# A change to a kernel

A Trainium2 kernel in Tile. Each change is traced through the code before it is run; then its result is given, and at the end why.

## The inputs

From the reference program:

~~~python
D_MODEL = 1024
BATCH = 1
SEQ = 512
DEPTH = 2
GRID_W = 64
CTX_LEN = 256
N_MOD = 6
N_BRANCH = 3
NORM_EPS = 1e-6
RNN_WIDTH = D_MODEL
RNN_BLOCKS = 16
RNN_BLOCK = RNN_WIDTH // RNN_BLOCKS
RNN_CONV = 4
RNN_PAD = (2, 1)
RNN_C = 8.0
ATTN_HEADS = 8
HEAD_DIM = 64
ATTN_WIDTH = ATTN_HEADS * 2 * HEAD_DIM
ROPE_PAIRS_AXIS = HEAD_DIM // 4
ROPE_BASE = 10000.0
Q_BLOCK = 128
CONV_WIDTH = D_MODEL
CONV_K = 31
CONV_PAD = ((CONV_K - 1) // 2, (CONV_K - 1) // 2)
D_FF = -(-8 * D_MODEL // (3 * 256)) * 256
OFF_RX = 0
OFF_K = OFF_RX + RNN_WIDTH
OFF_V = OFF_K + ATTN_WIDTH
CTX_COLS = OFF_V + ATTN_WIDTH
OFF_RG = CTX_COLS
OFF_Q = OFF_RG + RNN_WIDTH
OFF_CV = OFF_Q + ATTN_WIDTH
OFF_CG = OFF_CV + CONV_WIDTH
OFF_G = OFF_CG + CONV_WIDTH
IN_COLS = OFF_G + N_BRANCH * D_MODEL
kernel_name = 'hybrid_rglru_diffattn_conformer_dit'
~~~

The reference program's inputs, by name, type and shape:

~~~text
x: float32 [1, 512, 1024]
c: float32 [1, 1024]
ctx: float32 [1, 256, 1024]
c_ctx: float32 [1024]
w_mod: float32 [2, 1024, 6144]
b_mod: float32 [2, 6144]
g_norm1: float32 [2, 1024]
g_norm2: float32 [2, 1024]
w_in: float32 [2, 1024, 10240]
b_in: float32 [2, 10240]
rnn_conv_w: float32 [2, 4, 1024]
rnn_conv_b: float32 [2, 1024]
rnn_w_a: float32 [2, 2, 16, 64, 64]
rnn_b_a: float32 [2, 2, 1024]
rnn_w_x: float32 [2, 2, 16, 64, 64]
rnn_b_x: float32 [2, 2, 1024]
rnn_lambda: float32 [2, 2, 1024]
w_rnn_o: float32 [2, 1024, 1024]
lambda_qk: float32 [2, 4, 64]
g_subln: float32 [2, 128]
w_attn_o: float32 [2, 1024, 1024]
conv_dw_w: float32 [2, 31, 1024]
conv_dw_b: float32 [2, 1024]
conv_ln_g: float32 [2, 1024]
conv_ln_b: float32 [2, 1024]
w_conv_o: float32 [2, 1024, 1024]
w_out: float32 [2, 1024, 1024]
w_ffn_in: float32 [2, 1024, 5632]
w_ffn_out: float32 [2, 2816, 1024]
g_final: float32 [1024]
~~~

## The kernel

This version passes the check below. Parts that the changes do not touch are left out, as marked.

~~~python
import math
from contextlib import ExitStack
import concourse.bass as bass
import concourse.tile as tile
from concourse import bass_utils, mybir
from concourse.masks import make_identity
from concourse._compat import with_exitstack
F32 = mybir.dt.float32
F32R = mybir.dt.float32r
AF = mybir.ActivationFunctionType
ALU = mybir.AluOpType
AX = mybir.AxisListType
PSUM = bass.MemoryType.PSUM
DRAM = bass.MemoryType.DRAM
P = 128
D = 1024
NB = D // P
S = 512
C = 256
TA = S + C
SEG = [(0, S), (S, C)]
DEPTH = 2
EPS = 1e-6
DFF = 2816
CK = 31
O_RX, O_K, O_V, O_RG, O_Q, O_CV, O_CG, O_G = [i * D for i in range(8)]
PG1, PG2, PBIN, PCB, PDB, PGF = 0, 8, 16, 96, 104, 112
PCW, PBA, PBX, PLM, PLG, PLB, PSL = 128, 160, 176, 192, 208, 216, 224
# ... lines 29 to 34 stand in the diff
                       w_in, b_in, rnn_conv_w, rnn_conv_b, rnn_w_a, rnn_b_a, rnn_w_x, rnn_b_x, rnn_lambda, w_rnn_o,
                       lambda_qk, g_subln, w_attn_o, conv_dw_w, conv_dw_b, conv_ln_g, conv_ln_b, w_conv_o,
                       w_out, w_ffn_in, w_ffn_out, g_final, rope_c, rope_s, out, dbg=None):
    nc = tc.nc
    act, vec, pe, sy, gp = nc.scalar, nc.vector, nc.tensor, nc.sync, nc.gpsimd
    dbg = dbg or {}
    cp = ctx.enter_context(tc.tile_pool(name="cp", bufs=1))
    up = ctx.enter_context(tc.tile_pool(name="up", bufs=16))
    ap = ctx.enter_context(tc.tile_pool(name="ap", bufs=16))
    tp = ctx.enter_context(tc.tile_pool(name="tp", bufs=20))
    wp = ctx.enter_context(tc.tile_pool(name="wp", bufs=2))
    sp = ctx.enter_context(tc.tile_pool(name="sp", bufs=24))
    pp = ctx.enter_context(tc.tile_pool(name="pp", bufs=2, space=PSUM))
    dp = ctx.enter_context(tc.tile_pool(name="dp", bufs=1, space=DRAM))
    def ut():
        return up.tile([P, TA], F32R, tag="u", name="u")
    def at(dt=F32R):
        return ap.tile([P, TA], dt, tag="a", name="a")
    def tt(dt=F32):
        return tp.tile([P, 813], dt, tag="t", name="t")
    def ttr():
        return tt(F32R)
    def st(n=8):
        return sp.tile([P, 8], F32, tag="s", name="s")
    turn = [0]
    def sq():
        return pp.tile([P, 1024], F32, tag="sq", name="sq", bufs=2)
    def big():
        turn[0] = 0 if attn[0] else (turn[0] + 1) % 3
        return sq() if turn[0] else pp.tile([P, 1024], F32, tag="big", name="big", bufs=1)
    attn = [False]
    def small():
        return pp.tile([P, 512], F32, tag="small", name="small", bufs=2)
    def raw():
        return wp.tile([P, 1024], F32, tag="raw", name="raw", bufs=3)
    ident = cp.tile([P, P], F32, tag="ident", name="ident")
    make_identity(nc, ident)
    ones = cp.tile([P, P], F32, tag="ones", name="ones")
    gp.memset(ones, 1.0)
    meanv = cp.tile([P, 1], F32, tag="meanv", name="meanv")
    gp.memset(meanv, 1.0 / (32 * D))
    nmeanv = cp.tile([P, 1], F32, tag="nmeanv", name="nmeanv")
    gp.memset(nmeanv, -1.0 / (32 * D))
    epsv = cp.tile([P, 1], F32, tag="epsv", name="epsv")
# ... lines 79 to 81 left out
    gws = [cp.tile([P, 4, P], F32, tag=f"gw{i}", name=f"gw{i}") for i in range(2)]
# ... lines 83 to 85 left out
    thg = [[dp.tile([P, TA], F32, tag=f"thg{r}_{j}", name=f"thg{r}_{j}") for j in range(NB)] for r in range(3)]
    vsp = [dp.tile([P, TA], F32, tag=f"vsp{j}", name=f"vsp{j}") for j in range(NB)]
    part = [dp.tile([P, TA], F32, tag=f"part{j}", name=f"part{j}") for j in range(NB)]
# ... lines 89 to 98 left out
    def load_params(l):
# ... lines 100 to 125 left out
        ps = big()
# ... lines 127 to 134 left out
        r.sl = cp.tile([P, 1], F32, tag=f"sl{l}", name=f"sl{l}")
# ... lines 136 to 141 left out
        act.activation(w, ab, AF.Exp, scale=-1.0)
# ... lines 143 to 151 left out
        vec.scalar_tensor_tensor(q, q, 1.0, z, op0=ALU.add, op1=ALU.mult)
        vec.tensor_scalar(w, lm, -1.0, 0.0, op0=ALU.mult, op1=ALU.max)
        vec.scalar_tensor_tensor(q, q, 2.0, w, op0=ALU.mult, op1=ALU.add)
        r.c2 = cp.tile([P, 16], F32, tag=f"c2{l}", name=f"c2{l}")
        r.c4 = cp.tile([P, 16], F32, tag=f"c4{l}", name=f"c4{l}")
# ... lines 157 to 170 left out
        r.A = [cp.tile([P, 8, 2], F32, tag=f"A{l}{i}", name=f"A{l}{i}") for i in range(2)]
        return r
    def mod_steps(l, r, ch):
        ps = small()
# ... lines 175 to 181 left out
        ev = tt()
# ... lines 183 to 187 left out
        src = ps2[:, 0:256].rearrange("p (h q r) -> p h q r", h=2, q=4)
# ... lines 189 to 205 left out
    def drain(g):
        while True:
            try:
                next(g)
            except StopIteration as e:
                return e.value
    def wload(w, r0, nk, c0):
        rt = raw()
        n = nk * P
        sy.dma_start(rt[:, 0:n].rearrange("p (k c) -> p k c", c=P),
                     w[r0:r0 + n, c0:c0 + P].rearrange("(k p) c -> p k c", p=P))
        return rt
    def wsplit(rt, nk, later=None):
        n = nk * P
        hi = wp.tile([P, 1024], F32R, tag="whi", name="whi")
        lo = wp.tile([P, 1024], F32R, tag="wlo", name="wlo")
        act.copy(hi[:, 0:n], rt[:, 0:n])
        if later is None:
            vec.tensor_sub(lo[:, 0:n], rt[:, 0:n], hi[:, 0:n].bitcast(F32))
        else:
            later.append(lambda: vec.tensor_sub(lo[:, 0:n], rt[:, 0:n], hi[:, 0:n].bitcast(F32)))
        return hi, lo
    def kstep(ps, x, hi, lo, k, nk, segs):
        ws = slice(k * P, (k + 1) * P)
# ... lines 230 to 234 left out
    def gemm_steps(xs, w, r0, c0, segs):
        nk = len(xs)
        with tc.high_priority():
            hi, lo = wsplit(wload(w, r0, nk, c0), nk)
        ps = big()
        for k in range(nk):
            kstep(ps, xs[k], hi, lo, k, nk, segs)
            if k % 2 == 1 and k < nk - 1:
                yield 1
        tick()
        return ps
    def gemm(*args):
        return drain(gemm_steps(*args))
    def split(src, T, pool_tile, bias=0.0, scale=1.0):
        hi, lo = pool_tile(), pool_tile()
        if not isinstance(bias, float):
            act.activation(hi[:, 0:T], src, AF.Identity, bias=bias, scale=1.0)
            vec.scalar_tensor_tensor(lo[:, 0:T], src, bias, hi[:, 0:T].bitcast(F32), op0=ALU.add, op1=ALU.subtract)
        elif isinstance(scale, float) and scale == 1.0:
            act.copy(hi[:, 0:T], src)
            vec.tensor_sub(lo[:, 0:T], src, hi[:, 0:T].bitcast(F32))
        else:
            act.activation(hi[:, 0:T], src, AF.Identity, bias=0.0, scale=scale)
            vec.scalar_tensor_tensor(lo[:, 0:T], src, scale, hi[:, 0:T].bitcast(F32), op0=ALU.mult, op1=ALU.subtract)
        return hi, lo
    def colsum(fn, T, coef):
        segs = [s for s in SEG if s[0] < T]
        acc = big()
        for j in range(NB):
            b = fn(j)
            q = 32 * (j % 4)
            for s0, n in segs:
                pe.matmul(acc[q:q + 32, s0:s0 + n], ones[:, 0:32], b[:, s0:s0 + n], start=(j < 4), stop=(j >= 4))
        ev = tt()
        act.copy(ev[:, 0:T], acc[:, 0:T])
        ps = small()
        for b in range(T // P):
            pe.matmul(ps[:, b:b + 1], ev[:, b * P:(b + 1) * P], coef, start=True, stop=True)
        return ps[:, 0:T // P]
    def bcast(cols, T):
        ps = big()
        for b in range(T // P):
            dg = sp.tile([P, P], F32, tag="dg", name="dg", bufs=3)
            vec.tensor_scalar_mul(dg, ident, cols[:, b:b + 1])
            pe.matmul(ps[:, b * P:(b + 1) * P], ones, dg, start=True, stop=True)
        return ps
    def rstd_of(fn, T):
        ms = colsum(fn, T, meanv)
        n = T // P
        r = st()
        act.activation(r[:, 0:n], ms, AF.Sqrt, bias=epsv)
        r2 = st()
        vec.reciprocal(r2[:, 0:n], r[:, 0:n])
        return bcast(r2, T)
    def square(src, T):
        sq = tt()
        act.activation(sq[:, 0:T], src, AF.Square)
        return sq
    def norm_mod(h, T, r, i, segs):
        rs = rstd_of(lambda j: square(h[j][:, 0:T], T), T)
# ... lines 295 to 310 left out
    for tb in range(6):
        xr = raw()
# ... lines 313 to 323 left out
    drain(mod_steps(0, prm[0], 0))
    drain(mod_steps(0, prm[0], 1))
    sy.dma_start(cosT, rope_c)
    sy.dma_start(sinT, rope_s)
    for l in range(DEPTH):
        r = prm[l]
        co = l < DEPTH - 1
        T = TA if co else S
        segs = SEG if co else SEG[:1]
        def pb(off, b):
            i = PBIN + off // P + b
            return r.p[:, i:i + 1]
        def dump(name, ts, n):
            if name in dbg and l == dbg["l"]:
                for j, t in enumerate(ts):
                    o = t
                    if isinstance(t, tuple):
                        o = tt()
                        vec.tensor_add(o[:, 0:n], t[0][:, 0:n].bitcast(F32), t[1][:, 0:n].bitcast(F32))
                    sy.dma_start(dbg[name][j * P:(j + 1) * P, 0:n], o[:, 0:n])
        u = norm_mod(h, TA, r, 0, SEG)
        dump("u", u, TA)
        def gate_block(br, b):
            g = gemm(u, w_in[l], 0, O_G + br * D + b * P, segs)
            gs = tt()
            act.activation(gs[:, 0:T], g[:, 0:T], AF.Tanh, bias=pb(O_G + br * D, b), scale=0.5)
            sy.dma_start(thg[br][b][:, 0:T], gs[:, 0:T])
        def value_block(hd):
            v = gemm(u, w_in[l], 0, O_V + hd * P, SEG)
            vs = tt()
            act.activation(vs[:, 0:TA], v[:, 0:TA], AF.Identity, bias=pb(O_V, hd), scale=1.0)
            vt = big()
            for kb in range(6):
                pe.transpose(vt[:, kb * P:(kb + 1) * P], vs[:, kb * P:(kb + 1) * P], ident)
            vtm = tt()
            act.copy(vtm[:, 0:TA], vt[:, 0:TA])
            sy.dma_start(vsp[hd], vtm[:, 0:TA])
# ... lines 361 to 367 stand in the diff
                    f = q.pop(0)
                    f[0](*f[1:])
        if l == 0:
            background.extend(mod_steps(0, r, ch) for ch in (GA1, SH2, SC2, GA2))
        z = []
        for b in range(NB):
            cv = gemm(u, w_in[l], 0, O_CV + b * P, segs)
            cg = gemm(u, w_in[l], 0, O_CG + b * P, segs)
            cvs, th, zp = tt(), tt(), tt()
            act.activation(cvs[:, 0:T], cv[:, 0:T], AF.Identity, bias=pb(O_CV, b), scale=1.0)
            act.activation(th[:, 0:T], cg[:, 0:T], AF.Tanh, bias=pb(O_CG, b), scale=0.5)
            gp.memset(zp[:, 0:15], 0.0)
            gp.memset(zp[:, 527:542], 0.0)
            if co:
                gp.memset(zp[:, 798:813], 0.0)
            for s0, n in segs:
                d0 = 15 if s0 == 0 else 542
                vec.scalar_tensor_tensor(zp[:, d0:d0 + n], th[:, s0:s0 + n], 1.0, cvs[:, s0:s0 + n],
                                         op0=ALU.add, op1=ALU.mult)
            W = 783 if co else 512
            acc = tt()
            vec.tensor_scalar(acc[:, 0:W], zp[:, 0:W], r.p[:, PDW + b:PDW + b + 1], r.p[:, PDB + b:PDB + b + 1],
                              op0=ALU.mult, op1=ALU.add)
            for k in range(1, CK - 1):
                i = PDW + k * 8 + b
                vec.scalar_tensor_tensor(acc[:, 0:W], zp[:, k:k + W], r.p[:, i:i + 1], acc[:, 0:W],
                                         op0=ALU.mult, op1=ALU.add)
            k = CK - 1
            i = PDW + k * 8 + b
            zc = at(F32)
            for s0, n in segs:
                d0 = 0 if s0 == 0 else 527
# ... lines 400 to 516 stand in the diff
                _, stage, f = todo.pop(0)
                f()
                n -= 1
        def rope_split(hd, t, n):
            sw, hi, lo = tt(), ttr(), ttr()
            def swap(q):
                act.copy(sw[32 * q:32 * q + 32, 0:S], t[32 * (q ^ 1):32 * (q ^ 1) + 32, 0:S])
            todo.extend((hd, s, f) for s, f in [
                (0, lambda: swap(0)), (0, lambda: swap(1)), (0, lambda: swap(2)), (0, lambda: swap(3)),
                (1, lambda: vec.tensor_mul(t[:, 0:S], t[:, 0:S], cosT)),
                (1, lambda: vec.tensor_mul(sw[:, 0:S], sw[:, 0:S], sinT)),
                (1, lambda: vec.tensor_add(t[:, 0:S], t[:, 0:S], sw[:, 0:S])),
                (2, lambda: act.copy(hi[:, 0:n], t[:, 0:n])),
                (3, lambda: vec.tensor_sub(lo[:, 0:n], t[:, 0:n], hi[:, 0:n].bitcast(F32)))])
            return hi, lo
        def q_job(hd):
            def done(ps):
                qs = tt()
                act.activation(qs[:, 0:T], ps[:, 0:T], AF.Identity, bias=pb(O_Q, hd), scale=0.125)
                heads[hd] = [rope_split(hd, qs, T)]
            return u, w_in[l], 0, O_Q + hd * P, segs, None, done
        def k_job(hd):
            def done(ps):
                ks = tt()
# ... lines 541 to 586 stand in the diff
                        load(i + 3)
                    if k == 4 and los:
                        los.pop()()
                    if k == nk - 1:
                        done(ps)
                    yield 1
        def scores(hd, qt):
            qhl, khl = heads[hd][0:2]
            ksegs = SEG if qt < 4 else SEG[1:]
            k0 = ksegs[0][0]
            kw = TA - k0
            sps = [sq(), sq()]
            qsl = slice(qt * P, (qt + 1) * P)
            for s0, n in ksegs:
                for i, (qq, kk) in enumerate(((0, 0), (0, 1), (1, 0))):
                    for m in range(2):
                        mr = slice(64 * m, 64 * m + 64)
                        pe.matmul(sps[m][:, s0:s0 + n], qhl[qq][mr, qsl], khl[kk][mr, s0:s0 + n],
                                  start=(i == 0), stop=(i == 2))
            mx, sm, f = st(), st(), st()
            es = [tt(), tt()]
            def expo(m):
                act.activation(es[m][:, 0:kw], sps[m][:, k0:TA], AF.Exp, bias=mx[:, m:m + 1],
                               accum_out=sm[:, m:m + 1])
            def combine():
                vec.reciprocal(f[:, 0:2], sm[:, 0:2])
                vec.scalar_tensor_tensor(f[:, 2:3], f[:, 1:2], sm[:, 0:1], r.nl, op0=ALU.mult, op1=ALU.mult)
                vec.scalar_tensor_tensor(es[0][:, 0:kw], es[1][:, 0:kw], f[:, 2:3], es[0][:, 0:kw],
                                         op0=ALU.mult, op1=ALU.add)
# ... lines 616 to 630 left out
        def mix(hd, qt, wt, f, kw):
            vtm, osb, ssq = heads[hd][2:5]
            nk = kw // P
# ... lines 634 to 640 left out
            jk = sp.tile([P, P], F32, tag="dg", name="jk", bufs=3)
            act.activation(jk, oq, AF.Square, accum_out=ssq[:, qt:qt + 1])
        def head_norm(hd):
            osb, ssq = heads[hd][3:5]
            ms2, rr, t1 = st(), st(), st()
            ss = slice(0, nq)
            def one():
                vec.tensor_scalar(ms2[:, ss], ssq[:, ss], 1.0 / P, EPS, op0=ALU.mult, op1=ALU.add)
            def two():
                act.activation(rr[:, ss], ms2[:, ss], AF.Ln)
                act.activation(rr[:, ss], rr[:, ss], AF.Exp, scale=-0.5)
            def three():
                vec.tensor_mul(t1[:, ss], rr[:, ss], rr[:, ss])
                vec.scalar_tensor_tensor(t1[:, ss], t1[:, ss], -0.5, ms2[:, ss], op0=ALU.mult, op1=ALU.mult)
                vec.scalar_tensor_tensor(rr[:, ss], t1[:, ss], 1.5, rr[:, ss], op0=ALU.add, op1=ALU.mult)
                for qt in range(nq):
                    oq = osb[:, qt * P:(qt + 1) * P]
                    gp.tensor_scalar_mul(oq, oq, rr[:, qt:qt + 1])
            return [one, two, three, lambda: head_out(hd)]
        def head_out(hd):
            osb = heads[hd][3]
            hi, lo = at(), at()
            for g0, gn in ((0, 4), (4, 2)):
                if g0 >= nq:
                    break
                ot = small()
                for i in range(gn):
                    pe.transpose(ot[:, i * P:(i + 1) * P], osb[:, (g0 + i) * P:(g0 + i + 1) * P], ident)
                sl = slice(g0 * P, (g0 + gn) * P)
                act.activation(hi[:, sl], ot[:, 0:gn * P], AF.Identity, bias=0.0, scale=r.sl)
                vec.scalar_tensor_tensor(lo[:, sl], ot[:, 0:gn * P], r.sl, hi[:, sl].bitcast(F32),
# ... lines 672 to 684 stand in the diff
                share *= 5
# ... lines 686 to 692 stand in the diff
            nonlocal done_steps
            while done_steps + 0.5 < n and next(side, None) is not None:
# ... lines 695 to 705 stand in the diff
                    hd, qt = it
                    if qt == 0:
                        while len(heads.get(hd, ())) < 2:
                            fill_to(done_steps + 1)
                        while todo and todo[0][0] <= hd:
                            flush(1)
                        vtm = tt()
                        sy.dma_start(vtm[:, 0:TA], vsp[hd])
                        heads[hd] += [vtm, tt(), st()]
                    if i in (0, 1):
                        act.preload_act_table_set("natural_log_exp_and_others")
                    w, f, kw, expo1, combine = scores(hd, qt)
                    cur = (it, w, f, kw)
                    flush(2)
                fill_to(due[i][0])
                if before is None:
                    expo1()
                    combine()
                else:
# ... lines 725 to 749 stand in the diff
                ss = slice(s0, s0 + n)
                vec.scalar_tensor_tensor(dst[:, ss], ps[:, ss], r.mod[:, ga * 8 + j, v:v + 1], old[:, ss],
                                         op0=ALU.mult, op1=ALU.add)
        h = []
        for j in range(NB):
            hj = tt()
            sy.dma_start(hj[:, 0:T], hres[j][:, 0:T])
            ps = gemm(ms, w_out[l], 0, j * P, segs)
            resid(hj, ps, hj, GA1, j)
            h.append(hj)
        dump("h1", h, T)
        u = norm_mod(h, T, r, 1, segs)
        parts = [(0, 8), (8, 7), (15, 7)]
        if l == 0:
            prm.append(load_params(1))
            background.extend(mod_steps(1, prm[1], ch) for ch in range(6))
        def ffn_in(f):
            g = gemm(u, w_ffn_in[l], 0, f * P, segs)
            p = gemm(u, w_ffn_in[l], 0, DFF + f * P, segs)
            s = tt()
            act.activation(s[:, 0:T], g[:, 0:T], AF.Silu)
            vec.tensor_mul(s[:, 0:T], p[:, 0:T], s[:, 0:T])
            return s
        pend = []
        for pi, (f0, fn) in enumerate(parts):
            fs = [split(s[:, 0:T], T, at) for s in pend]
            for f in range(f0 + len(pend), f0 + fn):
                fs.append(split(ffn_in(f)[:, 0:T], T, at))
# ... lines 778 to 786 left out
    rs = rstd_of(lambda j: square(h[j][:, 0:S], S), S)
# ... lines 788 to 791 left out
        ps = small()
# ... lines 793 to 811 left out
def kernel(**inputs):
# ... lines 813 to 820 left out
    for name in _INS + ['rope_c', 'rope_s']:
        a = _np.ascontiguousarray(consts[name] if name in consts else inputs[name])
        arrays[f"in_{name}_dram"] = a
        args.append(nc.dram_tensor(f"in_{name}_dram", a.shape, _mybir.dt.from_np(a.dtype), kind="ExternalInput").ap())
    for i, (shape, dtype) in enumerate(_OUTS):
        dt = _mybir.dt.from_np(_np.dtype(dtype))
        args.append(nc.dram_tensor(f"out_{i}_dram", shape, dt, kind="ExternalOutput").ap())
# ... lines 828 to 832 left out
~~~

## The check

Each version is built for the chip and then run in the instruction-level simulator with its race detector on. The run must end, and the outputs must be finite and agree with the reference within bounds. A version can fail by a data race, a semaphore race, a deadlock, NaN or inf, wrong values, a read of memory that it has not written, or a refusal by the build. The simulator fills memory that was never written with NaN and refuses most reads of bytes that still belong to an earlier tile. Tile gives a tile its slot at its first write; tiles of one tag take their slots in the order in which the code first writes them, while other ready work may be reordered; a deadlock over slots is found when the kernel is built. The race detector takes semaphore waits and drains, with what follows from them, as order. Queue order serves between TensorE's matmuls and transposes, except in the row-tile case below; on another engine it does not order a compute instruction's write after an earlier compute instruction's read, whatever the distance. It also counts as data races, when nothing orders them, two engines on one PSUM bank and 32-partition quadrant, reads included; two matmuls from different row tiles of one tiling mode into one bank and quadrant; and two Pool instructions in which different Q7 cores both read or both write the same 16 partitions, the cores being counted from each operand's start partition. A wait on an engine's compute instruction covers its earlier compute instructions. Most reads of SBUF or PSUM bytes last written under another tensor's name are refused, padding included.

## Change 1, to the kernel above

~~~diff
--- before.py
+++ after.py
@@ -29,6 +29,9 @@
 PDW, PBM = 256, 512
 NP = 560
 LEAD = 12
+FILL = [[3, 3, 3, 3, 3, 3, 2, 2, 4, 2], [3, 3, 3, 3, 3, 3, 2, 2, 4, 2]]
+FILL_RNN = [[0, 0, 0, 1, 1, 1, 1, 0], [0, 0, 0, 1, 1, 1, 1, 0]]
+GELU = math.sqrt(2.0 / math.pi)
 SH1, SC1, GA1, SH2, SC2, GA2 = range(6)
 @with_exitstack
 def kernel_body(ctx: ExitStack, tc: tile.TileContext, x, c, ctxt, c_ctx, w_mod, b_mod, g_norm1, g_norm2,
@@ -361,7 +364,7 @@
         fill = []
         for b in range(NB):
             fill += [(value_block, b), (gate_block, 2, b), (gate_block, 0, b)]
-        fill_a = [(gate_block, 1, b) for b in range(NB)]
+        fill += [(gate_block, 1, b) for b in range(NB)]
         def filler(q, n=1):
             for _ in range(n):
                 if q:
@@ -400,117 +403,251 @@
                 vec.scalar_tensor_tensor(zc[:, s0:s0 + n], zp[:, d0 + k:d0 + k + n], r.p[:, i:i + 1],
                                          acc[:, d0:d0 + n], op0=ALU.mult, op1=ALU.add)
             z.append(zc)
-            filler(fill, 3 if b < 4 else 2)
-        def layer_norm():
-            mu = colsum(lambda j: z[j], T, nmeanv)
+            filler(fill, FILL[l][b])
+        ac, ar, aa, ms, held = [], [], [], [], []
+        early, late, heads, todo = [], [], {}, []
+        nq = T // P
+        def wide():
+            return pp.tile([P, 1024], F32, tag="big", name="big", bufs=1)
+        def norm_lane():
             n = T // P
-            mc = st()
-            act.copy(mc[:, 0:n], mu)
-            mb = bcast(mc, T)
+            acc, ev, mc, rs = [], [], st(), st()
+            def add(j, src):
+                q = 32 * (j % 4)
+                if j == 0:
+                    acc.append(wide())
+                for s0, w in segs:
+                    pe.matmul(acc[-1][q:q + 32, s0:s0 + w], ones[:, 0:32], src[:, s0:s0 + w],
+                              start=(j < 4), stop=(j >= 4))
+            def evac():
+                ev.append(tt())
+                act.copy(ev[-1][:, 0:T], acc[-1][:, 0:T])
+            def turn(coef):
+                acc.append(small())
+                for b in range(n):
+                    pe.matmul(acc[-1][:, b:b + 1], ev[-1][:, b * P:(b + 1) * P], coef, start=True, stop=True)
+            def mean():
+                act.copy(mc[:, 0:n], acc[-1][:, 0:n])
+            def spread(cols):
+                acc.append(wide())
+                for b in range(n):
+                    dg = sp.tile([P, P], F32, tag="dg", name="dg", bufs=3)
+                    vec.tensor_scalar_mul(dg, ident, cols[:, b:b + 1])
+                    pe.matmul(acc[-1][:, b * P:(b + 1) * P], ones, dg, start=True, stop=True)
+            sqs = {}
+            def center(j):
+                vec.tensor_add(z[j][:, 0:T], z[j][:, 0:T], acc[-1][:, 0:T])
+            def square_(j):
+                sqs[j] = tt()
+                act.activation(sqs[j][:, 0:T], z[j][:, 0:T], AF.Square)
+            def root():
+                act.activation(rs[:, 0:n], acc[-1][:, 0:n], AF.Sqrt, bias=epsv)
+                vec.reciprocal(rs[:, 0:n], rs[:, 0:n])
+            n1 = {}
+            def silu(j):
+                n1[j] = tt()
+                vec.tensor_mul(n1[j][:, 0:T], z[j][:, 0:T], acc[-1][:, 0:T])
+                act.activation(n1[j][:, 0:T], n1[j][:, 0:T], AF.Silu, bias=r.p[:, PLB + j:PLB + j + 1],
+                               scale=r.p[:, PLG + j:PLG + j + 1])
+            def parts(j):
+                ac.append(split(n1.pop(j)[:, 0:T], T, at))
+            head = [lambda j=j: add(j, z[j]) for j in range(NB - 1)]
+            tail = [lambda: add(NB - 1, z[NB - 1]), None, evac, None, lambda: turn(nmeanv), None, mean, None,
+                    lambda: spread(mc), None]
+            tail += [lambda j=j: center(j) for j in range(NB)]
+            for j in range(NB + 2):
+                if j < NB:
+                    tail.append(lambda j=j: square_(j))
+                if j > 1:
+                    tail.append(lambda j=j: add(j - 2, sqs.pop(j - 2)))
+            tail += [None, evac, None, lambda: turn(meanv), None, root, None, None, None, lambda: spread(rs), None]
             for j in range(NB):
-                vec.tensor_add(z[j][:, 0:T], z[j][:, 0:T], mb[:, 0:T])
-            rs = rstd_of(lambda j: square(z[j][:, 0:T], T), T)
+                tail += [lambda j=j: silu(j), lambda j=j: parts(j)]
+            return head, tail
+        class Block:
+            pass
+        blocks = {}
+        def rx_job(b):
+            k = blocks[b] = Block()
+            k.gw = gws[b % 2]
+            def start():
+                for g, wsrc in ((0, rnn_w_a), (2, rnn_w_x)):
+                    for e in range(2):
+                        sy.dma_start(k.gw[64 * e:64 * e + 64, g:g + 2, 64 * e:64 * e + 64],
+                                     wsrc[l, :, 2 * b + e].rearrange("d i o -> i d o"))
+            def cw(i):
+                return r.p[:, PCW + i * 8 + b:PCW + i * 8 + b + 1]
+            def done(rx):
+                xp = k.xp = tt()
+                gp.memset(xp[:, 0:2], 0.0)
+                gp.memset(xp[:, 514:516], 0.0)
+                gp.memset(xp[:, 772:773], 0.0)
+                act.activation(xp[:, 2:514], rx[:, 0:S], AF.Identity, bias=pb(O_RX, b), scale=1.0)
+                act.activation(xp[:, 516:772], rx[:, S:TA], AF.Identity, bias=pb(O_RX, b), scale=1.0)
+            def one():
+                k.a0 = tt()
+                vec.tensor_scalar(k.a0[:, 0:770], k.xp[:, 0:770], cw(0), r.p[:, PCB + b:PCB + b + 1],
+                                  op0=ALU.mult, op1=ALU.add)
+            def tap(i):
+                vec.scalar_tensor_tensor(k.a0[:, 0:770], k.xp[:, i:770 + i], cw(i), k.a0[:, 0:770],
+                                         op0=ALU.mult, op1=ALU.add)
+            def last(s0, n):
+                if s0 == 0:
+                    k.xr = tt()
+                d0 = 0 if s0 == 0 else 514
+                vec.scalar_tensor_tensor(k.xr[:, s0:s0 + n], k.xp[:, d0 + 3:d0 + 3 + n], cw(3), k.a0[:, d0:d0 + n],
+                                         op0=ALU.mult, op1=ALU.add)
+                if s0:
+                    del k.a0, k.xp
+            def after(rx):
+                done(rx)
+                early.extend([one, lambda: tap(1), lambda: tap(2), lambda: last(*SEG[0]), lambda: last(*SEG[1])])
+            return u, w_in[l], 0, O_RX + b * P, SEG, start, after
+        def rg_job(b):
+            k = blocks[b]
+            def done(rg):
+                k.ge = tt()
+                act.activation(k.ge[:, 0:T], rg[:, 0:T], AF.Identity, bias=pb(O_RG, b), scale=1.0)
+                early.extend([g1, g2, g3, g4, g5])
+                late.extend(late_steps(b))
+            def g1():
+                k.gx = tt()
+                vec.tensor_mul(k.gx[:, 0:T], k.ge[:, 0:T], k.ge[:, 0:T])
+            def g2():
+                vec.tensor_scalar(k.gx[:, 0:T], k.gx[:, 0:T], GELU * 0.044715, GELU, op0=ALU.mult, op1=ALU.add)
+            def g3():
+                vec.tensor_mul(k.gx[:, 0:T], k.gx[:, 0:T], k.ge[:, 0:T])
+            def g4():
+                act.activation(k.gx[:, 0:T], k.gx[:, 0:T], AF.Tanh)
+            def g5():
+                vec.scalar_tensor_tensor(k.ge[:, 0:T], k.gx[:, 0:T], 1.0, k.ge[:, 0:T], op0=ALU.add, op1=ALU.mult)
+                del k.gx
+            return u, w_in[l], 0, O_RG + b * P, segs, None, done
+        def late_steps(b):
+            k = blocks[b]
+            k.th, k.ti, k.al, k.tl = [None] * 2, [None] * 2, [None] * 2, [None] * 2
+            A = slice(0, TA)
+            def gate(g):
+                k.ps = wide()
+                for s0, n in SEG:
+                    pe.matmul(k.ps[:, s0:s0 + n], k.gw[:, g, :], k.xr[:, s0:s0 + n], start=True, stop=True)
+            def bend(to, d, base):
+                to[d] = tt()
+                hb = r.p[:, base + d * 8 + b:base + d * 8 + b + 1]
+                act.activation(to[d][:, A], k.ps[:, A], AF.Tanh, bias=hb, scale=0.5)
+                del k.ps
+            def t_log(d):
+                c2 = r.c2[:, d * 8 + b:d * 8 + b + 1]
+                k.tl[d] = tt()
+                act.activation(k.tl[d][:, A], k.th[d][:, A], AF.Tanh, bias=c2, scale=c2)
+            def decay(d):
+                c2 = r.c2[:, d * 8 + b:d * 8 + b + 1]
+                k.al[d] = tt()
+                act.activation(k.al[d][:, A], k.th[d][:, A], AF.Exp, bias=c2, scale=c2)
+            def decay2(d):
+                c4 = r.c4[:, d * 8 + b:d * 8 + b + 1]
+                act.activation(k.th[d][:, A], k.th[d][:, A], AF.Exp, bias=c4, scale=c4)
+            def t_in(d):
+                vec.scalar_tensor_tensor(k.ti[d][:, A], k.ti[d][:, A], 1.0, k.xr[:, A], op0=ALU.add, op1=ALU.mult)
+                if d:
+                    del k.xr
+            def expm1(d):
+                vec.scalar_tensor_tensor(k.tl[d][:, A], k.th[d][:, A], 1.0, k.tl[d][:, A], op0=ALU.add, op1=ALU.mult)
+                k.th[d] = None
+            def root(d):
+                act.activation(k.tl[d][:, A], k.tl[d][:, A], AF.Sqrt, scale=-0.25)
+            def b_in_(d):
+                vec.tensor_mul(k.ti[d][:, A], k.ti[d][:, A], k.tl[d][:, A])
+            def scan(d, ctx_part):
+                hh, al, ti = k.tl[d], k.al[d], k.ti[d]
+                s0, n = SEG[1 if ctx_part else 0]
+                sl = slice(s0, s0 + n)
+                if d == 0:
+                    init = 0.0 if ctx_part else hh[:, TA - 1:TA]
+                    vec.tensor_tensor_scan(hh[:, sl], al[:, sl], ti[:, sl], init, op0=ALU.mult, op1=ALU.add)
+                else:
+                    init = 0.0 if ctx_part else hh[:, S:S + 1]
+                    vec.tensor_tensor_scan(hh[:, sl][:, ::-1], al[:, sl][:, ::-1], ti[:, sl][:, ::-1], init,
+                                           op0=ALU.mult, op1=ALU.add)
+                if not ctx_part:
+                    k.al[d] = k.ti[d] = None
+            def join():
+                vec.tensor_add(k.tl[0][:, 0:T], k.tl[0][:, 0:T], k.tl[1][:, 0:T])
+                k.tl[1] = None
+            def gated():
+                o = k.tl[0]
+                vec.scalar_tensor_tensor(o[:, 0:T], o[:, 0:T], 0.5, k.ge[:, 0:T], op0=ALU.mult, op1=ALU.mult)
+                del k.ge
+            def out():
+                if b < 2:
+                    held.append(k)
+                else:
+                    parts(k)
             res = []
-            for j in range(NB):
-                n1 = tt()
-                vec.tensor_mul(n1[:, 0:T], z[j][:, 0:T], rs[:, 0:T])
-                act.activation(n1[:, 0:T], n1[:, 0:T], AF.Silu, bias=r.p[:, PLB + j:PLB + j + 1],
-                               scale=r.p[:, PLG + j:PLG + j + 1])
-                res.append(split(n1[:, 0:T], T, at))
+            for d in range(2):
+                res += [lambda d=d: gate(d), lambda d=d: bend(k.th, d, PBA), None,
+                        lambda d=d: gate(2 + d), lambda d=d: bend(k.ti, d, PBX),
+                        lambda d=d: t_log(d), lambda d=d: decay(d), lambda d=d: decay2(d),
+                        lambda d=d: t_in(d), lambda d=d: expm1(d)]
+            res += [lambda: root(0), lambda: root(1)]
+            for d in range(2):
+                res += [lambda d=d: b_in_(d), lambda d=d: scan(d, True), lambda d=d: scan(d, False)]
+            return res + [join, gated, out]
+        def parts(k):
+            ar.append(split(k.tl[0][:, 0:T], T, at))
+            k.tl[0] = None
+        def c_job(b):
+            ld = []
+            def start():
+                ld.append(tt())
+                sy.dma_start(ld[0][:, 0:T], thg[2][b][:, 0:T])
+            def done(ps):
+                g = ld.pop()
+                vec.scalar_tensor_tensor(g[:, 0:T], g[:, 0:T], 1.0, ps[:, 0:T], op0=ALU.add, op1=ALU.mult)
+                sy.dma_start(part[b][:, 0:T], g[:, 0:T])
+                if b == NB - 1:
+                    while held:
+                        parts(held.pop(0))
+            return ac, w_conv_o[l], 0, b * P, segs, start, done
+        def r_job(b):
+            ld = []
+            def start():
+                for src in (thg[0][b], part[b]):
+                    t = tt()
+                    sy.dma_start(t[:, 0:T], src[:, 0:T])
+                    ld.append(t)
+            def done(ps):
+                g, pr = ld
+                vec.scalar_tensor_tensor(g[:, 0:T], g[:, 0:T], 1.0, ps[:, 0:T], op0=ALU.add, op1=ALU.mult)
+                vec.tensor_add(g[:, 0:T], g[:, 0:T], pr[:, 0:T])
+                sy.dma_start(part[b][:, 0:T], g[:, 0:T])
+                ld.clear()
+            return ar, w_rnn_o[l], 0, b * P, segs, start, done
+        def gate_job(br, b):
+            def done(ps):
+                gs = tt()
+                act.activation(gs[:, 0:T], ps[:, 0:T], AF.Tanh, bias=pb(O_G + br * D, b), scale=0.5)
+                sy.dma_start(thg[br][b][:, 0:T], gs[:, 0:T])
+            return u, w_in[l], 0, O_G + br * D + b * P, segs, None, done
+        def value_job(hd):
+            def done(v):
+                vs = tt()
+                act.activation(vs[:, 0:TA], v[:, 0:TA], AF.Identity, bias=pb(O_V, hd), scale=1.0)
+                def turn():
+                    vt = wide()
+                    for kb in range(6):
+                        pe.transpose(vt[:, kb * P:(kb + 1) * P], vs[:, kb * P:(kb + 1) * P], ident)
+                    vtm = tt()
+                    act.copy(vtm[:, 0:TA], vt[:, 0:TA])
+                    sy.dma_start(vsp[hd], vtm[:, 0:TA])
+                early.extend([None, None, turn])
+            return u, w_in[l], 0, O_V + hd * P, SEG, None, done
+        def fill_jobs(n):
+            res = []
+            for _ in range(min(n, len(fill))):
+                f = fill.pop(0)
+                res.append(value_job(f[1]) if f[0] is value_block else gate_job(*f[1:]))
             return res
-        ac = layer_norm()
-        filler(fill, len(fill))
-        dump("zc", ac, T)
-        ms = []
-        def project_steps(ys, w, br, stage):
-            for b in range(NB):
-                g = tt()
-                sy.dma_start(g[:, 0:T], thg[br][b][:, 0:T])
-                if stage > 0:
-                    pr = tt()
-                    sy.dma_start(pr[:, 0:T], part[b][:, 0:T])
-                ps = yield from gemm_steps(ys, w, 0, b * P, segs)
-                o = g
-                vec.scalar_tensor_tensor(o[:, 0:T], g[:, 0:T], 1.0, ps[:, 0:T], op0=ALU.add, op1=ALU.mult)
-                if stage > 0:
-                    vec.tensor_add(o[:, 0:T], o[:, 0:T], pr[:, 0:T])
-                if stage < 2:
-                    sy.dma_start(part[b][:, 0:T], o[:, 0:T])
-                else:
-                    ms.append(split(o[:, 0:T], T, ut, scale=0.5))
-                yield 1
-        def rnn_block(b):
-            gw = gws[b % 2]
-            for g, wsrc in ((0, rnn_w_a), (2, rnn_w_x)):
-                for e in range(2):
-                    sy.dma_start(gw[64 * e:64 * e + 64, g:g + 2, 64 * e:64 * e + 64],
-                                 wsrc[l, :, 2 * b + e].rearrange("d i o -> i d o"))
-            rx = gemm(u, w_in[l], 0, O_RX + b * P, SEG)
-            xp = tt()
-            gp.memset(xp[:, 0:2], 0.0)
-            gp.memset(xp[:, 514:516], 0.0)
-            gp.memset(xp[:, 772:773], 0.0)
-            act.activation(xp[:, 2:514], rx[:, 0:S], AF.Identity, bias=pb(O_RX, b), scale=1.0)
-            act.activation(xp[:, 516:772], rx[:, S:TA], AF.Identity, bias=pb(O_RX, b), scale=1.0)
-            a0, xr = tt(), tt()
-            def cw(k):
-                return r.p[:, PCW + k * 8 + b:PCW + k * 8 + b + 1]
-            vec.tensor_scalar(a0[:, 0:770], xp[:, 0:770], cw(0), r.p[:, PCB + b:PCB + b + 1], op0=ALU.mult, op1=ALU.add)
-            for k in (1, 2):
-                vec.scalar_tensor_tensor(a0[:, 0:770], xp[:, k:770 + k], cw(k), a0[:, 0:770], op0=ALU.mult, op1=ALU.add)
-            for s0, n in SEG:
-                d0 = 0 if s0 == 0 else 514
-                vec.scalar_tensor_tensor(xr[:, s0:s0 + n], xp[:, d0 + 3:d0 + 3 + n], cw(3), a0[:, d0:d0 + n],
-                                         op0=ALU.mult, op1=ALU.add)
-            rg = gemm(u, w_in[l], 0, O_RG + b * P, segs)
-            ge = tt()
-            act.activation(ge[:, 0:T], rg[:, 0:T], AF.Gelu_apprx_tanh, bias=pb(O_RG, b), scale=1.0)
-            hs = []
-            for d in range(2):
-                def gate(g, hb):
-                    ps = big()
-                    for s0, n in SEG:
-                        pe.matmul(ps[:, s0:s0 + n], gw[:, g, :], xr[:, s0:s0 + n], start=True, stop=True)
-                    th = tt()
-                    act.activation(th[:, 0:TA], ps[:, 0:TA], AF.Tanh, bias=hb, scale=0.5)
-                    return th
-                cc = d * 8 + b
-                th = gate(d, r.p[:, PBA + cc:PBA + cc + 1])
-                ti = gate(2 + d, r.p[:, PBX + cc:PBX + cc + 1])
-                c2, c4 = r.c2[:, cc:cc + 1], r.c4[:, cc:cc + 1]
-                al, tl = tt(), tt()
-                act.activation(al[:, 0:TA], th[:, 0:TA], AF.Exp, bias=c2, scale=c2)
-                act.activation(tl[:, 0:TA], th[:, 0:TA], AF.Tanh, bias=c2, scale=c2)
-                act.activation(th[:, 0:TA], th[:, 0:TA], AF.Exp, bias=c4, scale=c4)
-                vec.scalar_tensor_tensor(tl[:, 0:TA], th[:, 0:TA], 1.0, tl[:, 0:TA], op0=ALU.add, op1=ALU.mult)
-                act.activation(tl[:, 0:TA], tl[:, 0:TA], AF.Sqrt, scale=-0.25)
-                vec.scalar_tensor_tensor(ti[:, 0:TA], ti[:, 0:TA], 1.0, xr[:, 0:TA], op0=ALU.add, op1=ALU.mult)
-                vec.tensor_mul(ti[:, 0:TA], ti[:, 0:TA], tl[:, 0:TA])
-                hh = tl
-                if d == 0:
-                    vec.tensor_tensor_scan(hh[:, S:TA], al[:, S:TA], ti[:, S:TA], 0.0, op0=ALU.mult, op1=ALU.add)
-                    vec.tensor_tensor_scan(hh[:, 0:S], al[:, 0:S], ti[:, 0:S], hh[:, TA - 1:TA],
-                                           op0=ALU.mult, op1=ALU.add)
-                else:
-                    vec.tensor_tensor_scan(hh[:, S:TA][:, ::-1], al[:, S:TA][:, ::-1], ti[:, S:TA][:, ::-1], 0.0,
-                                           op0=ALU.mult, op1=ALU.add)
-                    vec.tensor_tensor_scan(hh[:, 0:S][:, ::-1], al[:, 0:S][:, ::-1], ti[:, 0:S][:, ::-1],
-                                           hh[:, S:S + 1], op0=ALU.mult, op1=ALU.add)
-                hs.append(hh)
-            o = hs[0]
-            vec.tensor_add(o[:, 0:T], o[:, 0:T], hs[1][:, 0:T])
-            vec.tensor_mul(o[:, 0:T], o[:, 0:T], ge[:, 0:T])
-            return split(o[:, 0:T], T, at)
-        ar = [rnn_block(0)]
-        drain(project_steps(ac, w_conv_o[l], 2, 0))
-        for b in range(1, NB):
-            ar.append(rnn_block(b))
-            if b % 2 == 1:
-                filler(fill_a)
-        dump("ar", ar, T)
-        nq = T // P
-        heads, aa = {}, []
-        todo = []
         def flush(n):
             stage = None
             while todo and n > 0 and stage in (None, todo[0][1]):
@@ -541,46 +678,31 @@
                 act.activation(ks[:, 0:TA], ps[:, 0:TA], AF.Identity, bias=pb(O_K, hd), scale=1.0)
                 heads[hd].append(rope_split(hd, ks, TA))
             return u, w_in[l], 0, O_K + hd * P, SEG, None, done
-        def r_job(b):
-            ld = []
-            def start():
-                for src in (thg[0][b], part[b]):
-                    t = tt()
-                    sy.dma_start(t[:, 0:T], src[:, 0:T])
-                    ld.append(t)
-            def done(ps):
-                g, pr = ld
-                vec.scalar_tensor_tensor(g[:, 0:T], g[:, 0:T], 1.0, ps[:, 0:T], op0=ALU.add, op1=ALU.mult)
-                vec.tensor_add(g[:, 0:T], g[:, 0:T], pr[:, 0:T])
-                sy.dma_start(part[b][:, 0:T], g[:, 0:T])
-            return ar, w_rnn_o[l], 0, b * P, segs, start, done
-        def g_job(b):
-            def done(ps):
-                gs = tt()
-                act.activation(gs[:, 0:T], ps[:, 0:T], AF.Tanh, bias=pb(O_G + D, b), scale=0.5)
-                sy.dma_start(thg[1][b][:, 0:T], gs[:, 0:T])
-            return u, w_in[l], 0, O_G + D + b * P, segs, None, done
         def product_stream(jobs):
             raws, ws = {}, {}
             def load(i):
                 if i < len(jobs) and i not in raws:
-                    raws[i] = wload(*jobs[i][1:2], jobs[i][2], len(jobs[i][0]), jobs[i][3])
+                    raws[i] = wload(*jobs[i][1:2], jobs[i][2], NB, jobs[i][3])
             def prep(i):
                 if i < len(jobs) and i not in ws:
                     load(i)
-                    ws[i] = wsplit(raws[i], len(jobs[i][0]), los)
+                    ws[i] = wsplit(raws[i], NB, los)
             los = []
             prep(0)
             los.pop()()
             load(1)
             load(2)
             for i, (xs, w, r0, c0, sg, start, done) in enumerate(jobs):
+                if i in marks:
+                    marks[i]()
                 if start:
                     start()
                 hi, lo = ws[i]
-                ps = big()
-                nk = len(xs)
+                ps = big() if i >= first else sq()
+                nk = NB
                 for k in range(nk):
+                    while len(xs) <= k:
+                        pop(norm or late)
                     kstep(ps, xs[k], hi, lo, k, nk, sg)
                     if k == 2:
                         prep(i + 1)
@@ -672,13 +794,26 @@
                                          op0=ALU.mult, op1=ALU.subtract)
             aa.append((hi, lo))
         tiles = [(hd, qt) for hd in range(NB) for qt in range(nq)]
-        jobs = [q_job(0), k_job(0)] + [r_job(b) for b in range(NB)]
+        n_conv, n_norm = FILL[l][NB:]
+        jobs, marks, due_late = fill_jobs(n_conv), {}, []
+        with_norm = len(jobs)
+        jobs += [rx_job(0), rg_job(0)] + fill_jobs(n_norm) + [rx_job(1), rg_job(1)]
+        due_late.append(len(jobs))
+        jobs += [c_job(b) for b in range(NB)]
+        due_late.append(len(jobs))
+        for b in range(2, NB):
+            jobs += [rx_job(b), rg_job(b)]
+            due_late.append(len(jobs))
+            jobs += fill_jobs(FILL_RNN[l][b])
+        jobs += [q_job(0), k_job(0)]
+        first = len(jobs)
+        due_late.append(first)
+        jobs += [r_job(b) for b in range(NB)]
         for hd in range(1, NB):
             jobs += [q_job(hd), k_job(hd)]
-        jobs += [g_job(f[2]) for f in fill_a]
-        fill_a.clear()
+        jobs += fill_jobs(len(fill))
         n_steps = 8 * len(jobs)
-        due, at_step = [], 16.0
+        due, at_step = [], 8.0 * first
         for hd, qt in tiles:
             share = 16 / nq if co is False else (1.75 if qt < 4 else 4.5)
             if hd == 0:
@@ -686,7 +821,6 @@
             due.append((at_step + 0.3 * share + LEAD, at_step + share + LEAD))
             at_step += share
         due.append((n_steps, n_steps))
-        attn[0] = True
         side = product_stream(jobs)
         done_steps = 0
         def fill_to(n):
@@ -695,11 +829,36 @@
                 done_steps += 1
         def nothing():
             pass
+        def pop(lane):
+            f = lane.pop(0)
+            if f is not None:
+                f()
         with tc.manual_schedule(engines={mybir.EngineType.PE, mybir.EngineType.Activation, mybir.EngineType.DVE}):
-            fill_to(16 + LEAD)
+            norm_head, norm = norm_lane()
+            while norm_head:
+                pop(norm_head)
+            while done_steps < 8 * first:
+                fill_to(done_steps + 1)
+                if early:
+                    pop(early)
+                if done_steps > 8 * with_norm and norm:
+                    pop(norm)
+                elif late and done_steps > 8 * with_norm:
+                    end = min(8 * d for d in due_late + [n_steps] if 8 * d > done_steps)
+                    for _ in range(-(-len(late) // (end - done_steps))):
+                        pop(late)
+                flush(1)
+            while early:
+                pop(early)
+            while late:
+                pop(late)
+            dump("zc", ac, T)
+            dump("ar", ar, T)
+            attn[0] = True
+            fill_to(8 * first + LEAD)
             while todo:
                 flush(9)
-            before, late = None, []
+            before, after = None, []
             for i, it in enumerate(tiles + [None]):
                 cur, expo1, combine = None, nothing, nothing
                 if it is not None:
@@ -725,25 +884,42 @@
                     (bh, bq), w, f, kw = before
                     wt = turn_weights(w, kw, expo1)
                     combine()
-                    if late:
-                        late.pop(0)()
+                    if after:
+                        after.pop(0)()
                     flush(2)
                     fill_to(due[i][1])
                     mix(bh, bq, wt, f, kw)
-                    if late:
-                        late.pop(0)()
+                    if after:
+                        after.pop(0)()
                     if bq == nq - 1:
-                        late = head_norm(bh)
-                        late.pop(0)()
+                        after = head_norm(bh)
+                        after.pop(0)()
                     flush(2)
                 before = cur
             fill_to(n_steps)
             while todo:
                 flush(9)
-            while late:
-                late.pop(0)()
+            while after:
+                after.pop(0)()
         attn[0] = False
         dump("aa", aa, T)
+        def project_steps(ys, w, br, stage):
+            for b in range(NB):
+                g = tt()
+                sy.dma_start(g[:, 0:T], thg[br][b][:, 0:T])
+                if stage > 0:
+                    pr = tt()
+                    sy.dma_start(pr[:, 0:T], part[b][:, 0:T])
+                ps = yield from gemm_steps(ys, w, 0, b * P, segs)
+                o = g
+                vec.scalar_tensor_tensor(o[:, 0:T], g[:, 0:T], 1.0, ps[:, 0:T], op0=ALU.add, op1=ALU.mult)
+                if stage > 0:
+                    vec.tensor_add(o[:, 0:T], o[:, 0:T], pr[:, 0:T])
+                if stage < 2:
+                    sy.dma_start(part[b][:, 0:T], o[:, 0:T])
+                else:
+                    ms.append(split(o[:, 0:T], T, ut, scale=0.5))
+                yield 1
         drain(project_steps(aa, w_attn_o[l], 1, 2))
         def resid(dst, ps, old, ga, j):
             for v, (s0, n) in enumerate(segs):
~~~

### Trace

1. Hunks in order.
   - Constants: adds `FILL`, `FILL_RNN`, `GELU`.
   - Fill list: the eight gate-1 blocks join `fill`, and the conv loop pops by `FILL[l][b]`.
   - Large hunk: `layer_norm` becomes `norm_lane` and `rnn_block` becomes `rx_job`/`rg_job`/`late_steps`. Projections 2 and 0 become `c_job`/`r_job`. Tags are `t` (20), `a` (16), `s` (24), `big` (1), `small` (2), `dg` (3), plus the `gws` tiles and DRAM `thg`, `part`, `vsp`.
   - `product_stream`: `NB` for `len(xs)`, `sq()` below `first`, waits by `pop(norm or late)`.
   - Job list, deadlines, main loop under `manual_schedule`; attention's `late` renamed `after`; `project_steps` moved.

2. Fill accounting. Entries at indices 0, 3, ..., 21 are value blocks. `FILL` pops 3·6+2·2 = 22, indices 0 to 21, so all eight value blocks run in the conv loop. Ten remain: gate 2/7, gate 0/7, gate 1/0..7. `n_conv`=4, `n_norm`=2 and `FILL_RNN` at b=3..6 gives 4, total 10. `c_job(7)` reads `thg[2][7]`, written by the first job. `r_job(7)` reads `thg[0][7]`, written by the second. Each row has its writer first.

3. Can a value transpose take `wide()` while the norm accumulator holds the only `big` slot? PE order is fixed there, so this would be a slot cycle. Step 2 leaves no `value_job` in the queue, so `turn` never runs. Jobs below `first` take `sq()`, not `big()`. Closed.

4. Norm lane. `norm_head` runs add(0..6), and the tail starts with add(7). j<4 starts quadrants 0..3 and j≥4 adds to the same quadrants. By the Trainium skill's page "PSUM — Partial Sum Buffer", `first_mm` clears bits only over the bank and the quadrants written, so the four groups are independent. Then `evac`, `turn` in `small`, `mean`, `spread(mc)` in `wide`, eight `center` reads, then add(0) takes a new `wide`. `acc[-1]` names the right tile each time: turn's small for `mean` and `root`, spread's wide for `center` and `silu`. No second `wide` is first written before the last read of the preceding one has been placed.

5. Norm pace. The tail has 10+8+16+11+16 = 61 entries. `with_norm`=4 gives pops at steps 33 to 80: 48. `c_job(0)` starts at step 81 with `parts(0)` done. At k=1, `while len(xs) <= k` pops `silu(1)` and `parts(1)`, and so on to k=7. Norm is not empty before `ac` has eight entries, and those pops put only ACT and DVE work ahead of the matmul. No cycle.

6. Slots of tag `a`. `z` holds 8. After `parts(j)`: 2(j+1)+(7−j) = 9+j, so j=7 gives exactly 16. Blocks 0 and 1 go to `held`; `parts(held.pop(0))` comes after the last matmul of `c_job(7)`, the last reader of `ac`. Are both held by then? The deadline after the c jobs makes the last pre-deadline step pop ceil(len/1), all of `late`, before `c_job(7).done`. The order in `ar` is 0, 1, then 2..7. `ar` fills 16; head 0 spans 80 steps plus the lead and the r jobs need 64, so `head_out(0)` comes after their matmuls.

7. `gws` reuse. `rx_job(2).start` overwrites `gws[0]`. Block 0's four `gate` calls were popped before the c jobs ended. For b≥2, block b is due at the end of `rg_job(b+1)` and `rx_job(b+2)` starts later. So each gate matmul is traced before the overwriting DMA, and the framework's tracking orders the write after that read. The off-diagonal zeros are not touched by these DMAs, though their first writing is in left-out lines.

8. Slots of tag `t`. At its peak a late block holds ti0, al0, tl0, th1, ti1, tl1, al1, xr, ge: 9. Next block: xp, a0, xr, ge, gx, of which at most 4 live at once, plus gs. During c jobs: 9+2 for block 1 plus loads, about 13; when block 1 runs, block 0's held tile replaces its two. During q/k: `late` has 31 entries over 16 steps, two per step, and head 0's q keeps 4 tiles: about 14. All stay below 20. The `acc`, `ev`, `heads` and `raws` references outlive their readers, but release follows accesses, as the existing `heads` dictionary of eight heads requires.

9. PSUM `big` in late: `gate(0)`, `bend`, `gate(2)`, `bend`; each gate's reader is placed before the next gate's write. At `first` late is drained, `attn[0] = True` is set, and `big()` gives the same tag. Job `first` has not begun, since eight yields per job end exactly at 8·`first`.

10. Reads before writes. `one` and `tap` read xp up to column 771, `last` 3..514 and 517..772. Writes cover 0:2, 2:514, 514:516, 516:772, 772:773: complete. The rx early list has five entries against eight steps of rg, so `xr` exists before `late` is extended. g1..g5 pop in five steps, while `gated` is the next to last of 31; at two per step it comes after g5.

11. Arithmetic. gx = G + 0.044715·G·x², times x, tanh, then (1+tanh)·x; `gated` supplies 0.5: the tanh GELU. `t_log` and `decay` both read th before `decay2` overwrites it. `b_in_` reads tl before `scan` overwrites it. The context scan precedes the main one, whose init is `hh[:, TA-1:TA]` or `hh[:, S:S+1]`. All are SBUF operands; the one-PSUM-input rule of the skill's same PSUM page holds in `center`, `silu` and the `done` functions.

12. Names. `parts` as a function is called only before the later list assignment and is redefined in layer 1. `turn` inside `norm_lane` and `value_job` is local. `first`, `norm`, `late` are bound before the generator runs. `blocks[b]` is made by `rx_job` before `rg_job` reads it.

13. Background modulation for layer 0. Before the first `resid` reads `GA1`, `tick()` runs only in `gemm_steps`: 16+22 = 38 calls before the stream, then 8 in the attention projection and one in the first `w_out` product. Fewer than before. The steps per chunk and `tick` are in left-out lines, so no fault can be drawn from them; nearly ten calls per chunk suggest room.

14. Weighing. The riskiest new accesses are the `wide()` slot shared by norm and gates, closed by `if ... and norm` before `elif late` with no value job left, and the exactly full `a` tag, closed by the placement of `held`. The residual doubt is step 13 and the slot order under the fixed schedule. The forecast is that the version passes.

Verdict before the run: it passes the check (chance of passing: 80 in 100).

### Result

The version passed the check.

## Why change 1 passed

A near version read memory that it had not written, or went out of bounds:

~~~text
RuntimeError: Attempt to read data for psum tensor big_3898 (id: 80) accessed memory that's potentially conflicting with
  - big_3767 (line 411, id: 78)
~~~

From that version to this one:

~~~diff
--- before.py
+++ after.py
@@ -438,4 +438,5 @@
             def center(j):
                 vec.tensor_add(z[j][:, 0:T], z[j][:, 0:T], acc[-1][:, 0:T])
+            def square_(j):
                 sqs[j] = tt()
                 act.activation(sqs[j][:, 0:T], z[j][:, 0:T], AF.Square)
@@ -454,9 +455,8 @@
             tail = [lambda: add(NB - 1, z[NB - 1]), None, evac, None, lambda: turn(nmeanv), None, mean, None,
                     lambda: spread(mc), None]
+            tail += [lambda j=j: center(j) for j in range(NB)]
             for j in range(NB + 2):
                 if j < NB:
-                    tail.append(lambda j=j: center(j))
-                if j == 2:
-                    tail += [None] * NB
+                    tail.append(lambda j=j: square_(j))
                 if j > 1:
                     tail.append(lambda j=j: add(j - 2, sqs.pop(j - 2)))
~~~

The easy place to break is `center(j)`, which reads `acc[-1]`, "whichever tile was appended last". `add(j, src)` at `j == 0` does `acc.append(wide())`. Here `tail += [lambda j=j: center(j) for j in range(NB)]` puts all eight mean additions ahead of the loop holding the squares and the second `add(0, ...)`. So `acc[-1]` is still the broadcast mean from `spread(mc)` for every `center`.

The near version appended `center(j)`, square included, inside that loop. Its order was center 0, 1, 2, eight `None`, add 0, center 3. By then `acc[-1]` is the new accumulator. `add(0)` wrote only `acc[-1][q:q + 32, ...]` with q = 0, while `center(3)` reads all 128 partitions. Tag `big` has `bufs=1`, so partitions 32 to 127 still hold bytes written under the mean's name. The message fits: a read of `big_3898` meets bytes of `big_3767`. It names the tensors but not the instruction, so `center(3)` is the likely reader. Extra `None` entries could not help, since they move time and not the name. The deciding rule is the checker's, seen in the message; the wrong name comes from the code.

On a chip. No chip run of this version is shown, and a pass in the simulator leaves that open.

The trace in hindsight. Step 4 decided it: "eight `center` reads, then add(0) takes a new `wide`", with `acc[-1]` checked at each reader. Step 14 ranked the slot shared by norm and gates and the full `a` tag higher, not this name.

Step 5 is false in "at k=1, `while len(xs) <= k` pops `silu(1)` and `parts(1)`". The 48 pops cover 45 entries plus `silu(0)`, `parts(0)`, `silu(1)`; the main loop pops `parts(1)` after step 81, so the `while` pops nothing at k=1. At k=2 it pops `parts(2)`. The total of 61 holds. Step 1 is also false in "Projections 2 and 0 become `c_job`/`r_job`": `r_job` stood in the version before, and the change moves it and adds `ld.clear()`; only projection 2 becomes a new job.

Step 13 rested on left-out lines (`tick`, the chunk steps), step 7 partly on the unseen zeroing of `gws`; step 8's totals were estimates. The pass settles these doubts for the simulator.

To carry over. When work is cut into closures that find their tile through a mutable "latest" reference such as `acc[-1]`, list the order of appends and reads, and check that every reader of one tile is queued before the closure that appends the next.
